# A change to a kernel

A Trainium2 kernel in raw Bass. Each change is traced through the code before it is run; then its result is given, and at the end why.

## The inputs

From the reference program:

~~~python
D_MODEL = 2048
BATCH = 1
SEQ = 256
DEPTH = 1
MIX_WIDTH = D_MODEL
HEAD_DIM = 128
DELTA_WIDTH = MIX_WIDTH // 2
N_DELTA_HEADS = DELTA_WIDTH // HEAD_DIM
DILATED_WIDTH = MIX_WIDTH - DELTA_WIDTH
N_DILATED_HEADS = DILATED_WIDTH // HEAD_DIM
DILATION_PAIRS = ((128, 1), (512, 4), (2048, 16))
N_BRANCH = 3
ATTN_BLOCK = 128
DELTA_CHUNK = 64
SHORT_CONV_WIDTH = 5
FFN_CONV_WIDTH = 3
D_FF = 5632
ROPE_THETA = 500000.0
ROT_DIM = HEAD_DIM // 4
NORM_EPS = 1e-6
NEG_INF = -1e30
PROJ_WIDTH = 4 * DELTA_WIDTH + 4 * N_DELTA_HEADS + 3 * N_BRANCH * DILATED_WIDTH
CTX_LEN = 256
GRID_W = 64
W_BRANCH = D_MODEL // 2
NA_HEADS = 16
NA_HEAD_DIM = W_BRANCH // NA_HEADS
NA_WIN_H = 8
NA_WIN_W = 16
POOL_WINDOWS = (2, 4, 8, 16)
POOL_GROUPS = len(POOL_WINDOWS)
POOL_GROUP_DIM = W_BRANCH // POOL_GROUPS
RWKV_HEAD_DIM = 64
RWKV_HEADS = W_BRANCH // RWKV_HEAD_DIM
RWKV_LORA = 64
RMS_EPS = 1e-6
LNX_EPS = 64e-5
NEG_INF_2 = -1e30
D_IN = int(sum(IN_SIZES))
def setup_inputs(seed=0):
    out = dict(first_inputs(seed))
    for name, value in second_inputs(seed + 1).items():
        if name != "x":
            out[name + "_2"] = value
    return out
def setup_inputs(seed=0):
    import zlib
    import numpy as np
    out = dict(_drawn_inputs(seed))
    spreads = {}
    factors = {'norm_mix_w': 3.861,
     'delta_norm_w': 6.03,
     'norm_ffn_w': 3.936,
     'norm_final_w': 2.72,
     'norm_g_2': 3.874,
     'b_mod_2': 3.989,
     'na_rpb_2': 200.0,
     'pool_scale_2': 17.894,
     'rw_w2_2': 8.0,
     'rw_k_k_2': 38.0,
     'rw_k_a_2': 4.713,
     'rw_lnx_g_2': 64.0,
     'rw_lnx_b_2': 200.0}
    for name, (base, spread) in spreads.items():
        noise = np.random.default_rng([zlib.crc32(name.encode()), seed]).standard_normal(out[name].shape)
        drawn = base * np.exp(spread * noise) if base else spread * noise
        out[name] = jnp.asarray(drawn.astype(out[name].dtype))
    for name, factor in factors.items():
        out[name] = (out[name] * factor).astype(out[name].dtype)
    return out
~~~

## The kernel

This version passes the check below. Parts that the changes do not touch are left out, as marked.

~~~python
import concourse.bass as bass
from concourse import mybir
import numpy as np
F32 = mybir.dt.float32
FR = mybir.dt.float32r
I32 = mybir.dt.int32
ACT = mybir.ActivationFunctionType
ALU = mybir.AluOpType
AX = mybir.AxisListType
P = 128
D = 2048
KT = D // P
T = 256
# ... lines 14 to 17 left out
CHUNK = 64
# ... lines 19 to 28 left out
        self.eng, self.sem, self.n, self.it, self.per = eng, sem, 0, None, 0
    def enter(self, it, per):
        self.it, self.per, self.base = it, per, self.n
# ... lines 32 to 48 left out
def at(p, add=0, div=1, mul=1):
    k, it, per = p
# ... lines 51 to 54 left out
    same = lambda n: s // n == t // n
# ... lines 56 to 71 left out
    inv = (500000.0 ** (-np.arange(0, 32, 2, dtype=np.float32) / np.float32(32))).astype(np.float32)
# ... lines 73 to 83 left out
    same = lambda n: s // n == t // n
# ... lines 85 to 97 left out
def pool_matrices():
    s, t = np.arange(T)[:, None], np.arange(T)[None, :]
    out = np.zeros((T, 4, T), np.float32)
    for g, win in enumerate((2, 4, 8, 16)):
        lo, hi = np.maximum(t - win // 2, 0), np.minimum(t + win // 2, T)
        out[:, g] = ((s >= lo) & (s < hi)) / (hi - lo).astype(np.float32) - (s == t)
    return out.reshape(TT, P, 4, T).transpose(1, 2, 0, 3)
def dilated_masks():
# ... lines 106 to 108 left out
    for b, (window, dil) in enumerate(((128, 1), (512, 4), (2048, 16))):
        half = window // (2 * dil)
        ok = ((q - k) % dil == 0) & (np.abs(q - k) <= half * dil)
# ... lines 112 to 114 left out
def program(nc, a, out):
    base = -(-nc.sbuf_base // 64) * 64
    sems, mem = {}, {}
    def S(name):
        if name not in sems:
            sems[name] = nc.alloc_semaphore(name)
        return sems[name]
# ... lines 122 to 134 left out
    one = lambda name: consts[:, cc[name][0]:cc[name][0] + 1]
# ... lines 136 to 150 left out
    sums = small[:, CUR + 144:CUR + 208].rearrange("p (k t d j) -> p k t d j", k=4, t=TT, d=2)
# ... lines 152 to 175 left out
    inv = lambda name, k: place(name, I0 + 4 * k, [P, 2, 4, P])
    Rr, Vn, Kt = inv("Rr", 6), inv("Vn", 7), inv("Kt", 8)
    sq = place("sq", I0, [P, KT, T])
    PS = nc.alloc_psum_tensor("banks", [P, 8, 512], F32)
    banks = [PS[:, i, :] for i in range(8)]
# ... lines 181 to 187 left out
    for name, per, trips in plan:
# ... lines 189 to 205 left out
    def project(pe, p, rhs, out_ap, tiles=KT, ready=None, middle=None):
# ... lines 207 to 209 left out
        for k in range(tiles):
            hi, lo = w_hi[:, s, k * P:(k + 1) * P], w_lo[:, s, k * P:(k + 1) * P]
# ... lines 212 to 216 left out
            last = nc.tensor.matmul(out_ap, lo, xh, start=False, stop=k == tiles - 1)
# ... lines 218 to 222 left out
    def wide_tile(out_ap, hi, lo, both, first_, last_):
        nc.tensor.matmul(out_ap, hi, both, start=first_, stop=False)
        return nc.tensor.matmul(out_ap[:, 0, :], lo, both[:, 0, :], start=False, stop=last_)
    def project_wide(pe, p, both, tiles=None):
# ... lines 227 to 229 left out
        for k in range(KT):
            if tiles:
                tiles(k)
            hi, lo = w_hi[:, s, k * P:(k + 1) * P], w_lo[:, s, k * P:(k + 1) * P]
            last = wide_tile(wide(p), hi, lo, both[:, :, k, :], k == 0, k == KT - 1)
        last.then_inc(S("panel_used"), 1)
    def project2(pe, p, rhs, bank, middle=None):
# ... lines 237 to 239 left out
        both = bank[:, :].rearrange("p (c t) -> p c t", c=2)
        for k in range(KT):
            hi, lo = w_hi[:, s, k * P:(k + 1) * P], w_lo[:, s, k * P:(k + 1) * P]
# ... lines 243 to 245 left out
            last = nc.tensor.matmul(both, lo, xh, start=False, stop=k == KT - 1)
# ... lines 247 to 261 left out
    two4 = lambda i, lo: PS[:, i:i + 2, lo:lo + T].rearrange("p d (m c) -> p d m c", c=CHUNK)
    by_dir = lambda t: t[:, :, :].rearrange("p (d m) c -> p d m c", d=2)
    def diag_blocks(o, left, right):
        for m in range(8):
            for c in range(2):
                last = nc.tensor.matmul(b8(o)[part(c), m, :], left[part(c), m, :], right[part(c), m, :], start=True, stop=True)
        return last
    def cross_blocks(o, lo, left, right):
        for m in range(4):
            for d in range(2):
                for q in range(2):
                    k = lo + m * CHUNK
                    last = nc.tensor.matmul(banks[o + d][part(q ^ d), k:k + CHUNK], left[part(q), 4 * d + m, :],
# ... lines 275 to 310 left out
    def inv_act(act, sg, F):
# ... lines 312 to 324 left out
        nc.scalar.copy(jBC[:, :, :, :].rearrange("p k d c -> p d k c"),
                       PS[:, 0:2, :].rearrange("p d (k c) -> p d k c", k=2)).then_inc(S("inv_act"), 1)
# ... lines 327 to 330 left out
        for l in range(3):
            act.wait_ge(S("inv_pe"), inv_at(INV_PE, sg, f"ya{l}"))
            nc.scalar.copy(jBC[:, 0], PS[:, 0:2, 0:T]).then_inc(S("inv_act"), 1)
# ... lines 334 to 337 left out
    def inv_dve(dve, ch, sg, F):
# ... lines 339 to 353 left out
        for l in range(3):
            dve.wait_ge(S("inv_pe"), inv_at(INV_PE, sg, f"ya{l}"))
# ... lines 356 to 418 left out
    def gates_pe(pe):
# ... lines 420 to 422 left out
        for k in range(KT):
            pe.wait_ge(S("xl_ready"), k + 1)
            hi, lo = w_hi[:, 0, k * P:(k + 1) * P], w_lo[:, 0, k * P:(k + 1) * P]
# ... lines 426 to 428 left out
            last = nc.tensor.matmul(pbank(p), lo, xh, start=False, stop=k == KT - 1)
# ... lines 430 to 468 left out
    def delta_pe(pe, it, fill):
# ... lines 470 to 508 left out
        for tau in range(2):
# ... lines 510 to 557 left out
            for j in range(4):
                for c in range(2):
                    for d in range(2):
                        ts = part(c ^ d)
                        last = nc.tensor.matmul(b4(d)[:, j, ts], state(tau, c)[:, d, j, :], qdec[:, d, j, ts],
                                                start=j == 0 and c == 0, stop=False, skip_group_check=True)
            last.then_inc(S("o_part"), 1)
            for c in range(2):
                pe.wait_ge(S("o_part"), n2(c + 1, 2))
                for j in range(4):
                    for d in range(2):
                        ts = part(c ^ d)
                        last = nc.tensor.matmul(b4(d)[:, j, ts], Vn[ts, c, j, :], QKT[ts, 4 * d + j, :],
                                                start=False, stop=c == 1, skip_group_check=True)
# ... lines 572 to 650 left out
    def delta_dve(dve, ch, it, fill):
# ... lines 652 to 801 left out
        nc.vector.scalar_tensor_tensor(mixed[:, it * 4:it * 4 + 4, :], PS[:, 0:4, 0:T], dnorm, Oacc[:, :, :],
# ... lines 803 to 898 left out
    def mix_pe(pe, seg):
        for n in range(MIX0[seg], MIX0[seg + 1]):
# ... lines 901 to 903 left out
            for q in range(4):
# ... lines 905 to 916 left out
                for k in range(4 * q, 4 * q + 4):
                    hi, lo = w_hi[:, s, k * P:(k + 1) * P], w_lo[:, s, k * P:(k + 1) * P]
# ... lines 919 to 921 left out
                    last = nc.tensor.matmul(pbank(p), lo, xh, start=False, stop=k == KT - 1)
                if q == 3:
                    last.then_inc(S("panel_used"), 1)
                if q == 2 and n > MIX0[seg] and n - 1 in MODS:
                    pe.wait_ge(S("proj_read"), at(mpanel(n - 1), 3))
                    nc.tensor.matmul(banks[6 + s][:, 384:386], modS[seg // 2][:, :], C("fold", 0, 2),
                                     start=False, stop=True, skip_group_check=True).then_inc(S("mod_folded"), 1)
# ... lines 929 to 944 left out
        bank = banks[6 + mpanel(n)[0] % 2]
        act.wait_ge(S("ev_ready"), n + 1)
        last = None
# ... lines 948 to 1010 left out
    def wout_tiles(pe, k0, k1):
        for j in range(2):
# ... lines 1013 to 1017 left out
            for k in range(k0, k1):
                hi, lo = w_hi[:, s, k * P:(k + 1) * P], w_lo[:, s, k * P:(k + 1) * P]
                last = wide_tile(wide(p), hi, lo, mx_two[:, :, k, :], k == 0, k == KT - 1)
# ... lines 1021 to 1083 left out
    def dil_act(act, fill):
        F = filler(fill)
        def swap(h, half):
            if half == 0 and h:
                act.wait_ge(S("roped"), h)
            if half == 0 and h < LAST:
                act.wait_ge(S(f"dil_loaded{h % 2}"), 32 * (h // 2 + 1))
            if half == 0 and h == LAST:
                act.wait_ge(S("ev_ready"), 9 * LAST + 6)
            r = slice(32 * half, 32 * half + 32)
            q = slice(32 - 32 * half, 64 - 32 * half)
# ... lines 1095 to 1135 left out
    def dil_dve(dve, ch, fill):
# ... lines 1137 to 1157 left out
        def at_most(k):
            left = iter(range(k))
            return lambda n=1: [F(1) for _ in range(n) if next(left, None) is not None]
# ... lines 1161 to 1341 left out
    def down_pe(pe):
        for g in range(KT * FT):
# ... lines 1344 to 1359 left out
            hi, lo = (w[:, s, (g % KT) * P:(g % KT + 1) * P] for w in (w_hi, w_lo))
            last = wide_tile(wide((c, None, 0)), hi, lo, h_two[:, :, kt, :], kt == 0, kt == FT - 1)
# ... lines 1362 to 1513 left out
    def na_half(pe, j, c, k0, k1):
        p = na_panel(0, j)
        s = p[0] % 2
        for k in range(k0, k1):
            if c == 0 and j == 0:
                pe.wait_ge(S("xk_ready"), KT + k + 1)
            hi, lo = w_hi[:, s, k * P:(k + 1) * P], w_lo[:, s, k * P:(k + 1) * P]
# ... lines 1521 to 1523 left out
            last = nc.tensor.matmul(o, lo, xk_hi(c, k), start=False, stop=k == KT - 1)
# ... lines 1525 to 1694 left out
    def pool_diff(act, g):
        act.wait_ge(S("pooled"), g + 1)
        nc.scalar.copy(PDF[:, :, :], PS[:, 1:3, 0:T]).then_inc(S("diff_copied"), 1)
# ... lines 1698 to 1757 left out
    rows = lambda k: slice(CHUNK * k, CHUNK * k + CHUNK)
# ... lines 1759 to 1879 left out
    def kv_pool(pool, k0, k1):
        for kt in range(k0, k1):
# ... lines 1882 to 1885 left out
            for h in range(2):
                for q in range(2):
                    c = q ^ h
                    pool.dma_start(vt_d[kt, h].rearrange("(b c t) v -> c t b v", b=8, c=2)[q], VS[u][rows(c), :, rows(h)]).then_inc(S("kv_stored"), 16)
# ... lines 1890 to 1897 left out
    for it_ in range(4):
        FILL += [("r", it_, j) for j in range(2)]
        for half in range(2):
            op = 2 * it_ + half
# ... lines 1902 to 1905 left out
            if half == 0:
# ... lines 1907 to 1918 left out
    def branch_tiles(p, b, o, k0, k1):
        s = p[0] % 2
        for k in range(k0, k1):
            c = (o * WT + k) * P
            hi, lo = w_hi[:, s, c:c + P], w_lo[:, s, c:c + P]
# ... lines 1924 to 1926 left out
            last = nc.tensor.matmul(wbank(p)[:, o, :], lo, xh, start=False, stop=k == WT - 1)
        return last
    def fill_pe(pe):
        for n in range(NF):
# ... lines 1931 to 1933 left out
            for q in range(4):
# ... lines 1935 to 1937 left out
                else:
                    for k in range(4 * q, 4 * q + 4):
                        hi, lo = w_hi[:, s, k * P:(k + 1) * P], w_lo[:, s, k * P:(k + 1) * P]
# ... lines 1941 to 1943 left out
                        last = nc.tensor.matmul(pbank(p), lo, xh, start=False, stop=k == KT - 1)
# ... lines 1945 to 1999 left out
        p = fpanel(n)
        g = GL[:, (3 * i + b) % 2]
        dve.wait_ge(S("panel_used"), at(p, 3))
        dve.wait_ge(S("proj_read"), at(p, 2))
        if b == 0:
            if i:
                dve.wait_ge(S("part_stored"), 16 * i)
            nc.vector.tensor_tensor(MG[:, :, :], wbank(p), g, ALU.mult).then_inc(S("proj_read"), 1)
        else:
            nc.vector.tensor_tensor(g, wbank(p), g, ALU.mult).then_inc(S("proj_read"), 1)
            dve.wait_ge(S("proj_read"), at(p, 3))
            nc.vector.tensor_tensor(MG[:, :, :], MG[:, :, :], g, ALU.add).then_inc(S("part_ready"), 1)
    def fill_dve(dve):
        for j in range(4 * NF):
            if j % 4 == 0 and j:
                fill_evict_dve(dve, j // 4 - 1)
            if j >= 4:
                dve_quarter(dve, j // 4 + 1, j % 4)
            yield
        fill_evict_dve(dve, NF - 1)
        dve_split(dve, fpanel(NF + 1))
    def fill_store(sp, n):
        if FILL[n] == ("branch", FILL[n][1], 1):
            i = FILL[n][1]
            sp.wait_ge(S("part_ready"), i + 1)
            sp.dma_start(part_d[i], MG[:, :, :]).then_inc(S("part_stored"), 16)
        if FILL[n][0] == "logit" and FILL[n][2:4] == (2, 1):
            i = FILL[n][1]
            sp.wait_ge(S("proj_read"), at(fpanel(n), 3))
            sp.dma_start(gate_d[i], GL[:, (3 * i + 2) % 2]).then_inc(S("gate_stored"), 16)
    NG = 16
    place8 = lambda name, kb: place(name, kb, [P, 8, CHUNK])
    iT, iA, iN, iX = (place8(n_, 64 + 2 * k) for k, n_ in enumerate(("iT", "iA", "iN", "iX")))
    iBC = place("iBC", 72, [P, 2, 2, T])
    iB, iC = (iBC[:, k].rearrange("p h (m c) -> p (h m) c", c=CHUNK) for k in range(2))
    iS = place("iS", 199, [P, 4, CHUNK])
    RH, U_, AakT = iC, place8("U_", 76), place8("AakT", 78)
    AR = place("AR", 92, [P, 2, 2, 4, CHUNK])
    TK = place("TK", 96, [P, 2, 2, 4, CHUNK])
    Vtok = place("Vtok", 100, [P, 2, 4, CHUNK])
    q4 = lambda name, kb: place(name, kb, [P, 4, P])
    LdE = q4("LdE", 102)
    LcE = (q4("Lc0", 104), q4("Lc1", 106))
    TmA = (q4("Tm0", 48), q4("Tm1", 50))
    AaKs, BTs = (q4("AaK0", 52), q4("AaK1", 186)), (q4("BT0", 54), q4("BT1", 162))
    XF = place8("XF", 80 + cc["chunk"][0] / 256)
    rtmp = place("rtmp", 94, [P, T])
    KIN = place("KIN", 56, [P, 2, 4, P])
    KDs = place("KDs", 62, [P, 2, T])
    Y_ = place("Y_", 196, [P, 2, T])
    WA = place("WA", 202, [P, 2, 2, P])
    St = [place(f"St{k}", kb, [P, 4, CHUNK]) for k, kb in enumerate((200, 201, 198))]
    SQy = place("SQy", 92, [P, 2, T])
    ELc = [s2(424 + 8 * k, 8).rearrange("p (m c) -> p m c", c=2) for k in range(2)]
    ct0 = cc["upto"][0]
    ctab = consts[:, ct0:ct0 + 8 * CHUNK]
    CT = lambda k: consts[:, ct0 + k * CHUNK:ct0 + (k + 1) * CHUNK]
    mask = lambda k, m: CT(k).rearrange("p (a c) -> p a c", a=1).to_broadcast([P, m, CHUNK])
    mask2 = lambda k, m: CT(k).rearrange("p (a b c) -> p a b c", a=1, b=1).to_broadcast([P, 2, m, CHUNK])
    b8 = lambda i: banks[i][:, :].rearrange("p (m c) -> p m c", m=8)
    pair = lambda i, lo, n: PS[:, i:i + 2, lo:lo + n]
    cur8 = lambda g: St[(g // 4 * 8 + g % 4 * 2) % 3]
    stv = lambda g, c: St[(2 * g + c) % 3]
    block_of = lambda d, tau: slice(P * (tau % 2 ^ d), P * (tau % 2 ^ d) + P)
    def along(ap, d):
        return ap if d == 0 else ap[:, :, ::-1]
    SLOTS = "ABCDEFGHIJ"
    def turns(i, slot):
        if slot not in SLOTS[:7] and i == NG:
            return 0
        return 1 if i in (0, NG) or (slot == "J" and i % 3 == 0) else 2
    mm_order, act_order, dve_order = [("wa", 0)], [("sigw", 0), ("sig", 0), ("exps", 0), ("kd", 0)], \
        [("s0", 0), ("cum", 0), ("t", 0), ("tilde", 0)]
    for i in range(NG + 1):
        b, s_ = i, i - 1
        it_, tau = divmod(b, 4)
        inv, st, nx = b < NG, s_ >= 0, b + 1 < NG
        late, last_, first_ = st and s_ % 4 >= 2, s_ % 4 == 3, st and s_ % 4 < 3
        back, back2, bonus = inv and tau == 0 and it_ > 0, inv and tau == 1 and it_ > 0, inv and tau == 3
        mm_order += [("n", b), ("pairs", b)] * inv + [("ap", s_, 0)] * st
        mm_order += [("u", s_, 0)] * st + [("s1", b)] * inv
        mm_order += [("ds", s_, 0)] * st + [("s2", b)] * inv
        mm_order += [("ap", s_, 1)] * st + [("s3", b)] * inv + [("wa", b + 1)] * nx
        mm_order += [("u", s_, 1)] * st + [("ys", s_)] * late + [("ya", b, 0)] * inv
        mm_order += [("ds", s_, 1)] * first_ + [("yb", b, 0)] * inv
        mm_order += [("y", s_)] * late + [("ya", b, 1)] * inv + [("bonus", it_)] * bonus
        mm_order += [("yb", b, 1), ("tok", b)] * inv
        mm_order += [("ya", b, 2)] * inv + [("ar", b)] * (inv and tau >= 2) + [("mean", it_ - 1)] * back
        mm_order += [("yb", b, 2), ("av", b)] * inv + [("var", it_ - 1)] * back
        act_order += [("n", b)] * inv + [("rh", s_, 0)] * st + [("std", it_ - 1)] * back2
        act_order += [("u", s_, 0)] * st + [("xs", b), ("b2", b)] * inv
        act_order += [("rh", s_, 1)] * st + [("sigw", b + 1)] * nx
        act_order += [("u", s_, 1)] * st + [("x", b, 0)] * inv + [("sig", b + 1)] * nx + [("bhi", it_ - 1)] * back2
        act_order += [("kd", b + 1)] * nx + [("x", b, 1)] * inv + [("exps", b + 1)] * nx + [("tok", b)] * inv
        act_order += [("x", b, 2)] * inv + [("sq", it_ - 1)] * back
        dve_order += [("a", b), ("x0", b), ("aak", b)] * inv + [("bonus_in", it_)] * bonus
        dve_order += [("state", s_, 0)] * st + [("x2", b), ("a4", b), ("x3", b)] * inv
        dve_order += [("epi", it_ - 1)] * back2 + [("y", b, 0)] * inv
        dve_order += [("xl", b, 0)] * inv + [("cum", b + 1), ("t", b + 1)] * nx + [("state", s_, 1)] * first_
        dve_order += [("s0", it_)] * back + [("blo", it_ - 1)] * back2
        dve_order += [("y", b, 1)] * inv + [("yacc", s_)] * late
        dve_order += [("xl", b, 1)] * inv + [("bonus", it_)] * bonus
        dve_order += [("y", b, 2)] * inv + [("ar", b)] * (inv and tau >= 2) + [("cent", it_ - 1)] * back
        dve_order += [("tilde", b + 1)] * nx + [("xl", b, 2)] * inv + [("varx", it_ - 1)] * back
        dve_order += [("rt", b + 1)] * (nx and (b + 1) % 4 >= 2)
    mm_order += [("mean", 3), ("var", 3)]
    act_order += [("sq", 3), ("std", 3), ("bhi", 3)]
    dve_order += [("cent", 3), ("varx", 3), ("epi", 3), ("blo", 3)]
    mm, aa, vv = Marks(mm_order), Marks(act_order), Marks(dve_order)
    def rw_pe(pe, fill):
        def F(n=1):
            for _ in range(n):
                next(fill, None)
        def wa(g):
            it_ = g // 4
            pe.wait_ge(S("wa_loaded"), 16 * (it_ + 1))
            for d in range(2):
                src_ = (LW, LWr)[d]
                n0 = ((256, 384, 0, 128)[g % 4], 128 * (g % 4))[d]
                for j in range(2):
                    for r, b in ((slice(0, 64), 0), (slice(64, 128), 1)):
                        last = nc.tensor.matmul(b4(b)[:, 2 * d + j, :], WA[r, d, j, :], src_[r, n0:n0 + P],
                                                start=True, stop=True)
            last.then_inc(S("rw_mm"), 1)
            mm.here("wa", g)
        def means(it_):
            pe.wait_ge(S("rw_dve"), vv("yacc", 4 * it_ + 3))
            for j in range(2):
                last = nc.tensor.matmul(banks[0][:, j * T:(j + 1) * T], C("pairs"), Y_[:, j, :], start=True, stop=True)
            last.then_inc(S("rw_mm"), 1)
            mm.here("mean", it_)
        def variances(it_):
            pe.wait_ge(S("rw_act"), aa("sq", it_))
            for j in range(2):
                last = nc.tensor.matmul(banks[1][:, j * T:(j + 1) * T], C("pairs"), SQy[:, j, :], start=True, stop=True)
            last.then_inc(S("rw_mm"), 1)
            mm.here("var", it_)
        def crossed(o, lo, left, right):
            for m in range(4):
                for h in range(2):
                    for q in range(2):
                        k = lo + m * CHUNK
                        last = nc.tensor.matmul(banks[o + h][rows(q ^ h), k:k + CHUNK], left[rows(q), 4 * h + m, :],
                                                right(q, 4 * h + m), start=True, stop=True)
            return last
        def level_a(b, l):
            pe.wait_ge(S("rw_dve"), vv("xl", b, l - 1) if l else vv("x3", b))
            crossed(4, 0, iN, lambda q, m: iX[rows(q), m, :])
            crossed(4, T, iX, lambda q, m: CT(7)[rows(q), :]).then_inc(S("rw_mm"), 1)
            mm.here("ya", b, l)
        def level_b(b, l):
            pe.wait_ge(S("rw_act"), aa("x", b, l))
# ... lines 2152 to 2163 stand in the diff
        def solved(g, c):
            pe.wait_ge(S("rw_act"), aa("rh", g, c))
# ... lines 2166 to 2173 stand in the diff
        def state_step(g, c):
            o = lambda h, m: banks[c][rows(h), T + m * CHUNK:T + (m + 1) * CHUNK]
            pe.wait_ge(S("rw_act"), aa("tok", g))
            for m in range(4):
                for h in range(2):
                    q = rows(c ^ h)
                    nc.tensor.matmul(o(h, m), TK[q, h, 1, m, :], Vtok[q, h, m, :], start=m == 0, stop=False, skip_group_check=True)
            pe.wait_ge(S("rw_act"), aa("u", g, c))
            for m in range(4):
                for h in range(2):
                    q = rows(c ^ h)
                    last = nc.tensor.matmul(o(h, m), TK[q, h, 0, m, :], U_[q, 4 * h + m, :], start=False, stop=True,
                                            skip_group_check=True)
            last.then_inc(S("rw_mm"), 1)
            mm.here("ds", g, c)
        out_y = lambda h, c, m: banks[2 + c][rows(h), m * CHUNK:(m + 1) * CHUNK]
        pe.wait_ge(S("lora_ready"), 1)
        pe.wait_ge(S("kk_root"), WT)
        wa(0)
        pe.wait_ge(S("whole_ready"), 5)
        F(4)
        v_turn(pe, WT - 1)
        F(4)
        for i in range(NG + 1):
            b, s_ = i, i - 1
            it_, tau = divmod(b, 4)
            inv, st, nx = b < NG, s_ >= 0, b + 1 < NG
            late = st and s_ % 4 >= 2
            back = inv and tau == 0 and it_ > 0
            AT_, BT_, AaK = (t_[b % 2] for t_ in (TmA, BTs, AaKs))
            if inv:
                pe.wait_ge(S("rw_dve"), vv("tilde", b))
                if b:
                    pe.wait_ge(S("rw_dve"), vv("xl", b - 1, 2))
# ... lines 2208 to 2214 stand in the diff
                if s_ > 0 and (s_ - 1) % 4 < 3:
                    pe.wait_ge(S("rw_dve"), vv("state", s_ - 1, 1))
                if it_ and tau == 0:
                    pe.wait_ge(S("rw_dve"), vv("bonus", it_ - 1))
                if it_ and tau == 1:
                    pe.wait_ge(S("rw_dve"), vv("varx", it_ - 1))
                for k, left in enumerate((BT_, AaK)):
                    for m in range(4):
# ... lines 2223 to 2229 stand in the diff
            if st:
                with_state(s_, 0)
            F(turns(i, "A"))
            if st:
                solved(s_, 0)
            if inv:
                pe.wait_ge(S("rw_dve"), vv("a", b))
                crossed(4, 0, iT, lambda q, m: iA[rows(q), m, :])
                crossed(4, T, iA, lambda q, m: iT[rows(q), m, :]).then_inc(S("rw_mm"), 1)
                mm.here("s1", b)
            F(turns(i, "B"))
            if inv:
                pe.wait_ge(S("rw_dve"), vv("aak", b))
            if st:
                state_step(s_, 0)
            if inv:
                pe.wait_ge(S("rw_act"), aa("b2", b))
                pe.wait_ge(S("rw_dve"), vv("x0", b))
                crossed(4, 0, iB, lambda q, m: iX[rows(q), m, :] if m < 4 else iS[rows(q), m - 4, :])
                crossed(4, T, iC, lambda q, m: iB[rows(q), m, :]).then_inc(S("rw_mm"), 1)
                mm.here("s2", b)
            F(turns(i, "C"))
            if st:
                with_state(s_, 1)
            if inv:
                pe.wait_ge(S("rw_dve"), vv("a4", b))
                for m in range(8):
                    for c in range(2):
                        last = nc.tensor.matmul(b8(4)[rows(c), m, :], iT[rows(c), m, :], iX[rows(c), m, :], start=True, stop=True)
                last.then_inc(S("rw_mm"), 1)
                mm.here("s3", b)
            if nx:
                wa(b + 1)
            F(turns(i, "D"))
            if st:
                solved(s_, 1)
            if late:
                for k in range(2):
                    for m in range(4):
                        for h in range(2):
                            last = nc.tensor.matmul(out_y(h, k, m), stv(s_, k)[rows(h), m, :], LcE[s_ % 2][rows(h), m, rows(k)],
                                                    start=m == 0, stop=False, skip_group_check=True)
                last.then_inc(S("rw_mm"), 1)
                mm.here("ys", s_)
            if inv:
                level_a(b, 0)
            F(turns(i, "E"))
            if st and s_ % 4 < 3:
                if nx:
                    pe.wait_ge(S("rw_act"), aa("sig", b + 1))
                state_step(s_, 1)
            if inv:
                level_b(b, 0)
            F(turns(i, "F"))
            if late:
                pe.wait_ge(S("rw_act"), aa("u", s_, 1))
                pe.wait_ge(S("rw_dve"), vv("ar", s_))
                pe.wait_ge(S("rw_mm"), mm("ys", s_))
                for k, right in ((1, None), (0, U_)):
                    for m in range(4):
                        for h in range(2):
                            for c in range(2):
                                q = rows(c ^ h)
                                v = Vtok[q, h, m, :] if right is None else right[q, 4 * h + m, :]
                                last = nc.tensor.matmul(out_y(h, c, m), v, AR[q, h, k, m, :], start=False, stop=k == 0,
                                                        skip_group_check=True)
                last.then_inc(S("rw_mm"), 1)
                mm.here("y", s_)
            if inv:
                level_a(b, 1)
            if inv and tau == 3:
                pe.wait_ge(S("rw_dve"), vv("bonus_in", it_))
                if nx:
                    pe.wait_ge(S("rw_act"), aa("sig", b + 1))
                for j in range(2):
                    last = nc.tensor.matmul(banks[0][:, j * T:(j + 1) * T], C("pairs"), KDs[:, j, :], start=True, stop=True)
                last.then_inc(S("rw_mm"), 1)
                mm.here("bonus", it_)
            F(turns(i, "G"))
            if not inv:
                continue
            level_b(b, 1)
            if late:
                pe.wait_ge(S("rw_dve"), vv("yacc", s_))
            elif st:
                pe.wait_ge(S("rw_act"), aa("u", s_, 1))
            for k, left in enumerate((BT_, AaK)):
                for m in range(4):
                    o = k * T + m * CHUNK
                    for h in range(2):
                        for c in range(2):
                            last = nc.tensor.matmul(banks[2 + h][rows(c ^ h), o:o + CHUNK], left[rows(h), m, rows(c)],
                                                    CT(7)[rows(h), :], start=True, stop=True)
            last.then_inc(S("rw_mm"), 1)
            mm.here("tok", b)
            F(turns(i, "H"))
            level_a(b, 2)
            if tau >= 2:
                pe.wait_ge(S("rw_act"), aa("tok", b))
                pe.wait_ge(S("rw_dve"), vv("rt", b))
                for k, left in enumerate((BT_, AaK)):
                    for m in range(4):
                        o = k * T + m * CHUNK
                        for h in range(2):
                            for c in range(2):
                                last = nc.tensor.matmul(banks[2 + h][rows(c ^ h), o:o + CHUNK], left[rows(h), m, rows(c)],
                                                        LcE[b % 2][rows(h), m, rows(c)], start=True, stop=True)
                last.then_inc(S("rw_mm"), 1)
                mm.here("ar", b)
            if back:
                means(it_ - 1)
            F(turns(i, "I"))
            level_b(b, 2)
            pe.wait_ge(S("vt_loaded"), 64 * (b + 1))
            if tau >= 2:
# ... lines 2345 to 2355 stand in the diff
                variances(it_ - 1)
            F(turns(i, "J"))
        means(3)
        F()
        variances(3)
        for _ in fill:
            pass
    def rw_act(act, fill):
        def F(n=1):
            for _ in range(n):
                next(fill, None)
        def sigmoids(g, k):
            it_ = g // 4
            if k == 0:
                act.wait_ge(S("rw_mm"), mm("wa", g))
            for m in range(4):
                d, j = divmod(m, 2)
                col = (2 * it_ + j) * 2 + d
                last = nc.scalar.activation((LdE, AaKs[g % 2])[k][:, m, :], b4(k)[:, m, :], ACT.Sigmoid,
                                            bias=(W0P, A0P)[k][:, col:col + 1])
            last.then_inc(S("rw_act"), 1)
            aa.here(("sigw", "sig")[k], g)
        def exps(g):
            Tm, Lc = TmA[g % 2], LcE[g % 2]
            act.wait_ge(S("rw_dve"), vv("cum", g))
            nc.scalar.activation(LdE[:, :, :], Lc[:, :, :], ACT.Exp, scale=-DECAY)
            nc.scalar.activation(Tm[:, :, :], Tm[:, :, :], ACT.Exp, scale=DECAY)
            nc.scalar.activation(Lc[:, :, :], Lc[:, :, :], ACT.Exp, scale=DECAY).then_inc(S("rw_act"), 1)
            aa.here("exps", g)
        def key_scale(g):
            it_, AaK = g // 4, AaKs[g % 2]
            act.wait_ge(S("rw_dve"), vv("t", g))
            for j in range(2):
                kd = AaK[:, j::2, :]
                col = 2 * it_ + j
                last = nc.scalar.activation(kd, kd, ACT.Identity, scale=KAP[:, col:col + 1], bias=KAI[:, col:col + 1])
            last.then_inc(S("rw_act"), 1)
            aa.here("kd", g)
        def squares(it_):
            act.wait_ge(S("rw_dve"), vv("cent", it_))
            nc.scalar.activation(SQy[:, :, :], Y_[:, :, :], ACT.Square).then_inc(S("rw_act"), 1)
            aa.here("sq", it_)
        def roots(it_):
            act.wait_ge(S("rw_dve"), vv("varx", it_))
            nc.scalar.activation(SQy[:, :, :], SQy[:, :, :], ACT.Sqrt).then_inc(S("rw_act"), 1)
            aa.here("std", it_)
        def highs(it_):
# ... lines 2403 to 2415 stand in the diff
            nc.scalar.copy(iBC[:, 0], pair(4, T, T)).then_inc(S("rw_act"), 1)
            aa.here("x", b, l)
        act.wait_ge(S("kv_stored"), 96 * (WT - 1))
        sigmoids(0, 0)
        F()
        v_mirror(act, WT - 1)
        sigmoids(0, 1)
        F()
        k_mirror(act, WT - 1)
        v_copy(act, WT - 1)
        exps(0)
        key_scale(0)
        F(6)
        act.wait_ge(S("kv_stored"), 96 * WT)
        for i in range(NG + 1):
            b, s_ = i, i - 1
            it_, tau = divmod(b, 4)
            inv, st, nx = b < NG, s_ >= 0, b + 1 < NG
            back, back2 = inv and tau == 0 and it_ > 0, inv and tau == 1 and it_ > 0
            if inv:
                act.wait_ge(S("rw_mm"), mm("n", b))
                nc.scalar.copy(iN[:, :, :].rearrange("p (h m) c -> p h (m c)", h=2), pair(4, 0, T)).then_inc(S("rw_act"), 1)
                aa.here("n", b)
            if st:
                right_side(s_, 0)
            if back2:
                roots(it_ - 1)
            F(turns(i, "A"))
            if st:
                solution(s_, 0)
            if inv:
                act.wait_ge(S("rw_dve"), vv("x0", b))
                nc.scalar.copy(iS[0:CHUNK, :, :], iX[CHUNK:P, 4:8, :])
                nc.scalar.copy(iS[CHUNK:P, :, :], iX[0:CHUNK, 4:8, :]).then_inc(S("rw_act"), 1)
                aa.here("xs", b)
                act.wait_ge(S("rw_mm"), mm("s1", b))
                nc.scalar.copy(iBC[:, :, :, :].rearrange("p k h c -> p h k c"),
                               PS[:, 4:6, :].rearrange("p h (k c) -> p h k c", k=2)).then_inc(S("rw_act"), 1)
                aa.here("b2", b)
            F(turns(i, "B"))
            F(turns(i, "C"))
            if st:
                right_side(s_, 1)
            if nx:
                sigmoids(b + 1, 0)
            F(turns(i, "D"))
            if st:
                solution(s_, 1)
            if inv:
                turned(b, 0)
            if nx:
                sigmoids(b + 1, 1)
            if back2:
                highs(it_ - 1)
            F(turns(i, "E"))
            F(turns(i, "F"))
            if nx:
                key_scale(b + 1)
            if inv:
                turned(b, 1)
            F(turns(i, "G"))
            if nx:
                exps(b + 1)
            if not inv:
                continue
            act.wait_ge(S("rw_mm"), mm("tok", b))
            nc.scalar.copy(TK[:, :, :, :, :].rearrange("p h k m c -> p h (k m c)"), pair(2, 0, 512)).then_inc(S("rw_act"), 1)
            aa.here("tok", b)
            F(turns(i, "H"))
            turned(b, 2)
            F(1)
            if back:
                squares(it_ - 1)
            F(turns(i, "I") - 1)
            F(turns(i, "J"))
        F()
        F()
        squares(3)
        F()
        F()
# ... lines 2496 to 2499 left out
    def rw_dve(dve, ch, fill):
# ... lines 2501 to 2503 left out
        def scans(g):
            dve.wait_ge(S("rw_act"), aa("sigw", g))
            if g >= 2:
                dve.wait_ge(S("rw_mm"), mm("ys", g - 2) if (g - 2) % 4 >= 2 else mm("ap", g - 2, 1))
# ... lines 2508 to 2511 left out
        def exclusive(g):
            Tm, Lc = TmA[g % 2], LcE[g % 2]
            nc.vector.tensor_tensor(Tm[:, :, :], Lc[:, :, :], LdE[:, :, :], ALU.subtract).then_inc(S("rw_dve"), 1)
            vv.here("cum", g)
        def rates(g):
            dve.wait_ge(S("rw_act"), aa("sig", g))
# ... lines 2518 to 2520 left out
        def b_tilde(g):
            dve.wait_ge(S("rw_dve"), vv("t", g))
            dve.wait_ge(S("rw_act"), aa("exps", g))
            nc.vector.tensor_tensor(BTs[g % 2][:, :, :], BTs[g % 2][:, :, :], LdE[:, :, :], ALU.mult)
        def keys(g):
            dve.wait_ge(S("rw_act"), aa("kd", g))
# ... lines 2527 to 2538 left out
        def a_tilde(g):
            Tm, Lc = TmA[g % 2], LcE[g % 2]
# ... lines 2541 to 2571 left out
        def inverse_root(it_, j):
            if j == 0:
                dve.wait_ge(S("rw_act"), aa("std", it_))
# ... lines 2575 to 2587 left out
        def lows(it_):
            dve.wait_ge(S("rw_act"), aa("bhi", it_))
# ... lines 2590 to 2593 left out
        p4 = lambda i, lo: pair(i, lo, T).rearrange("p h (m c) -> p h m c", c=CHUNK)
# ... lines 2595 to 2602 left out
        def masked(b, l):
            dve.wait_ge(S("rw_mm"), mm("ya", b, l))
            nc.vector.tensor_tensor(h4(iA), p4(4, 0), mask2(4 + l, 4), ALU.mult).then_inc(S("rw_dve"), 1)
            vv.here("y", b, l)
        def joined(b, l):
            dve.wait_ge(S("rw_mm"), mm("yb", b, l))
            nc.vector.tensor_tensor(h4(XF if l == 2 else iX), p4(4, 0), h4(iX), ALU.add).then_inc(S("rw_dve"), 1)
# ... lines 2610 to 2625 left out
        for i in range(NG + 1):
            b, s_ = i, i - 1
            it_, tau = divmod(b, 4)
            inv, st, nx = b < NG, s_ >= 0, b + 1 < NG
            late = st and s_ % 4 >= 2
            back, back2 = inv and tau == 0 and it_ > 0, inv and tau == 1 and it_ > 0
            if inv:
                dve.wait_ge(S("rw_mm"), mm("pairs", b))
                ch(nc.vector.tensor_tensor(h4(iT), p4(0, 0), mask2(0, 4), ALU.mult))
                dve.wait_ge(S("rw_act"), aa("n", b))
# ... lines 2636 to 2639 left out
                nc.vector.tensor_tensor(h4(AakT), p4(0, T), mask2(2, 4), ALU.mult).then_inc(S("rw_dve"), 1)
# ... lines 2641 to 2653 left out
            if st:
# ... lines 2655 to 2681 left out
            if st and s_ % 4 < 3:
# ... lines 2683 to 2691 left out
            if late:
                dve.wait_ge(S("rw_mm"), mm("y", s_))
                for d in range(2):
                    y = pair(2, 2 * d * CHUNK, 2 * CHUNK).rearrange("p c (j t) -> p c j t", j=2)
# ... lines 2696 to 2720 left out
            if tau >= 2:
                dve.wait_ge(S("rw_mm"), mm("ar", b))
                nc.vector.tensor_tensor(AR[:, :, :, :, :].rearrange("p h w m c -> p h (w m) c"),
                                        pair(2, 0, 512).rearrange("p h (m c) -> p h m c", c=CHUNK), mask2(3, 8),
# ... lines 2725 to 2756 left out
    def rw_pool(pool):
# ... lines 2758 to 2765 left out
        def values_in(g):
            it_, tau = divmod(g, 4)
            for d in range(2):
                n0 = ((256, 384, 0, 128)[tau], 512 + 128 * tau)[d]
                for h in range(2):
                    pool.dma_start(Vtok[:, h, 2 * d:2 * d + 2, :],
# ... lines 2772 to 2805 left out
    def tail_pe(pe):
        pe.wait_ge(S("rw_dve"), vv("blo", 2))
        for op in range(WT):
# ... lines 2809 to 2817 left out
            for k0, k1 in ((0, WT - 2), (WT - 2, WT)):
                if k0:
                    pe.wait_ge(S("rw_dve"), vv("blo", 3))
                for o in range(2):
                    for k in range(k0, k1):
                        c = (o * WT + k) * P
                        hi, lo = w_hi[:, s, c:c + P], w_lo[:, s, c:c + P]
# ... lines 2825 to 2827 left out
                        last = nc.tensor.matmul(first_out(o), lo, xh, start=False, stop=k == WT - 1)
# ... lines 2829 to 2925 left out
        for name, per, trips in plan:
# ... lines 2927 to 2989 left out
    def _(act):
# ... lines 2991 to 3004 left out
        rw_act(act, fill_act(act))
# ... lines 3006 to 3057 left out
def host_arrays(i):
# ... lines 3059 to 3083 left out
    rows = lambda v: np.broadcast_to(v.reshape(1, -1), (P, v.size))
    small = [per_channel(i["norm_mix_w"][0]), per_channel(i["norm_ffn_w"][0]), per_channel(i["norm_final_w"]), cw,
             rows(np.concatenate([i["a_log_fwd"][0], i["a_log_bwd"][0]])),
             rows(np.concatenate([i["dt_bias_fwd"][0], i["dt_bias_bwd"][0]])),
# ... lines 3088 to 3135 left out
~~~

## The check

Each version is built for the chip and then run in the instruction-level simulator with its race detector on. The run must end, and the outputs must be finite and agree with the reference within bounds. A version can fail by a data race, a semaphore race, a deadlock, NaN or inf, wrong values, a read of memory that it has not written, or a refusal by the build. The simulator fills memory that was never written with NaN and refuses most reads of bytes that still belong to an earlier tile.

## Change 1, to the kernel above

~~~diff
--- before.py
+++ after.py
@@ -2152,12 +2152,15 @@
             pe.wait_ge(S("rw_dve"), vv("y", b, l))
             crossed(4, 0, iB, lambda q, m: iA[rows(q), m, :]).then_inc(S("rw_mm"), 1)
             mm.here("yb", b, l)
+        def right_of(half, h, m, lo):
+            k = lo + (2 * h + m // 2) * CHUNK
+            return banks[2 + m % 2][rows(half), k:k + CHUNK]
         def with_state(g, c):
             pe.wait_ge(S("rw_mm"), mm("av", g))
             pe.wait_ge(S("rw_dve"), vv("state", g, 0) if c else vv("state", g - 1, 1) if g % 4 else vv("s0", g // 4))
             for m in range(4):
                 for h in range(2):
-                    last = nc.tensor.matmul(banks[2 + h][rows(c ^ h), m * CHUNK:(m + 1) * CHUNK], TmA[g % 2][rows(h), m, rows(c)],
+                    last = nc.tensor.matmul(right_of(c ^ h ^ m & 1, h, m, 0), TmA[g % 2][rows(h), m, rows(c)],
                                             stv(g, c)[rows(h), m, :], start=False, stop=True, skip_group_check=True)
             last.then_inc(S("rw_mm"), 1)
             mm.here("ap", g, c)
@@ -2166,8 +2169,8 @@
             pe.wait_ge(S("rw_dve"), vv("xl", g, 2))
             for m in range(4):
                 for h in range(2):
-                    q, k = rows(c ^ h), 4 * h + m
-                    last = nc.tensor.matmul(banks[2 + h][q, T + m * CHUNK:T + (m + 1) * CHUNK], XF[q, k, :], RH[q, k, :],
+                    q, k = rows(c ^ h ^ m & 1), 4 * h + m
+                    last = nc.tensor.matmul(right_of(c ^ h, h, m, T), XF[q, k, :], RH[q, k, :],
                                             start=True, stop=True)
             last.then_inc(S("rw_mm"), 1)
             mm.here("u", g, c)
@@ -2208,7 +2211,7 @@
                 for m in range(4):
                     for h in range(2):
                         for c in range(2):
-                            last = nc.tensor.matmul(banks[4 + h][rows(c ^ h), m * CHUNK:(m + 1) * CHUNK], AT_[rows(h), m, rows(c)],
+                            last = nc.tensor.matmul(banks[4 + h][rows(c ^ h ^ m & 1), m * CHUNK:(m + 1) * CHUNK], AT_[rows(h), m, rows(c)],
                                                     BT_[rows(h), m, rows(c)], start=True, stop=True)
                 last.then_inc(S("rw_mm"), 1)
                 mm.here("n", b)
@@ -2223,7 +2226,8 @@
                         o = k * T + m * CHUNK
                         for h in range(2):
                             for c in range(2):
-                                last = nc.tensor.matmul(banks[h][rows(c ^ h), o:o + CHUNK], left[rows(h), m, rows(c)],
+                                half = rows(c ^ h if k else c ^ h ^ m & 1)
+                                last = nc.tensor.matmul(banks[h][half, o:o + CHUNK], left[rows(h), m, rows(c)],
                                                         AT_[rows(h), m, rows(c)], start=True, stop=True)
                 last.then_inc(S("rw_mm"), 1)
                 mm.here("pairs", b)
@@ -2345,11 +2349,12 @@
                 pe.wait_ge(S("rw_dve"), vv("ar", b))
             else:
                 pe.wait_ge(S("rw_act"), aa("tok", b))
-            for m in range(4):
+            for i_ in range(2):
                 for h in range(2):
-                    for q in range(2):
-                        last = nc.tensor.matmul(banks[2 + h][rows(q), m * CHUNK:(m + 1) * CHUNK], AakT[rows(q), 4 * h + m, :],
-                                                Vtok[rows(q), h, m, :], start=m == 0, stop=False, skip_group_check=True)
+                    for m in (2 * i_, 2 * i_ + 1):
+                        for q in range(2):
+                            last = nc.tensor.matmul(right_of(q ^ m & 1, h, m, 0), AakT[rows(q), 4 * h + m, :], Vtok[rows(q), h, m, :],
+                                                    start=i_ == h == 0, stop=False, skip_group_check=True)
             last.then_inc(S("rw_mm"), 1)
             mm.here("av", b)
             if back:
@@ -2403,13 +2408,14 @@
             act.wait_ge(S("rw_dve"), vv("epi", it_))
             nc.scalar.copy(b_hi[:, 2 * WT + 2 * it_:2 * WT + 2 * it_ + 2, :], Y_[:, :, :]).then_inc(S("rw_act"), 1)
             aa.here("bhi", it_)
+        by_parity = lambda ap: ap.rearrange("p (k b) c -> p b k c", b=2)
         def right_side(g, c):
             act.wait_ge(S("rw_mm"), mm("ap", g, c))
-            nc.scalar.copy(iBC[:, 1], pair(2, 0, T)).then_inc(S("rw_act"), 1)
+            nc.scalar.copy(by_parity(iC), PS[:, 2:4, 0:T].rearrange("p b (k c) -> p b k c", c=CHUNK)).then_inc(S("rw_act"), 1)
             aa.here("rh", g, c)
         def solution(g, c):
             act.wait_ge(S("rw_mm"), mm("ys", g) if c and g % 4 >= 2 else mm("u", g, c))
-            nc.scalar.copy(U_[:, :, :].rearrange("p (h m) c -> p h (m c)", h=2), pair(2, T, T)).then_inc(S("rw_act"), 1)
+            nc.scalar.copy(by_parity(U_[:, :, :]), PS[:, 2:4, T:2 * T].rearrange("p b (k c) -> p b k c", c=CHUNK)).then_inc(S("rw_act"), 1)
             aa.here("u", g, c)
         def turned(b, l):
             act.wait_ge(S("rw_dve"), vv("y", b, l))
~~~

### Trace

1. The hunks, in order.
 - `right_of(half, h, m, lo)` is new: bank `2 + m % 2`, rows `half`, columns from `lo + (2*h + m//2)*64`.
 - `with_state` ("ap") now writes through it, half `c ^ h ^ m & 1`, `lo` 0, `start=False`.
 - `solved` ("u") reads `XF` and `RH` at half `c ^ h ^ m & 1` and writes half `c ^ h`, `lo` T, `start=True`.
 - "n" puts its output in banks 4 and 5 at half `c ^ h ^ m & 1`.
 - "pairs" does the same in banks 0 and 1 for `k == 0`; `k == 1` keeps `c ^ h`.
 - "av" has a new loop order, writes half `q ^ m & 1`, and has `start=i_ == h == 0`.
 - `right_side` and `solution` copy banks 2 and 3 to `iC` and `U_` through `by_parity`. No semaphore or count changes.

2. Expressions and names. In Python `&` binds tighter than `^`, so the half is c^h^(m&1), always 0 or 1. The largest column from `right_of` is T + (2+1)*64 + 64 = 512, the end of a 2 KiB bank. `right_of` is defined in `rw_pe` before its calls, and `by_parity` in `rw_act` before the loop that calls its users. `i_` differs from `i` and `it_`. This closes.

3. Do the copies put blocks under the old index 4h+m? `by_parity` splits the index as (k b) with b=2, so index = 2k+b. PSUM bank 2+b, block k holds b = m%2 and k = 2h+m//2. That gives 2(2h+m//2)+m%2 = 4h+m. For h=1, m=3: bank 3, block 3, index 7. `iC` is `iBC[:, 1]` merged to `(h m)`, which is contiguous, so the split is legal. Both sides are partition plus three dims, fp32, on ScalarE, which reads PSUM. This closes.

4. Does the inverse keep the halves straight? `iT` (pairs, k=0) and `iN` (n) both hold chunk c at c^h^(m&1). The later `crossed` calls map rows q to rows q^h for each index separately. For odd m the two chunks merely exchange labels through the whole chain, and `iS` swaps halves of 4..7 whatever the label. `XF` therefore ends at half c^h^(m&1), which is what `solved` reads. The table `CT` holds one mask applied alike at h=0 and h=1, where the chunks already sat in opposite halves; its contents are in lines left out, but this use shows it does not depend on the chunk.

5. Right-hand side and consumers. "av" reads `AakT[rows(q)]` with q = c^h, as `pairs` k=1 still writes, and `Vtok` at the same q. It writes half c^h^(m&1). `with_state` writes that same half, bank and block, and `RH` read by `solved` agrees. `solved` returns to half c^h, so `U_[q, 4*h+m]` in `state_step` and in the late "y" finds chunk c at q = c^h. The routing is right.

6. Could two row tiles hit one bank and half together? In "av", row tile q writes bank 2 half q and bank 3 half q^1, so each bank-half has one row tile. In `with_state` at c=0, bank 2 half h has row tile h; bank 3 half h^1 has row tile h. In `solved`, bank 2 half x is fed by rows x and bank 3 half x by rows x^1. Within each call the relation is one to one. "av" to "ap" is separated by `pe.wait_ge(S("rw_mm"), mm("av", g))`, and "ap" to "u" by the wait on "rh". This closes.

7. Start flags inside "av". `start` is true for i_=0, h=0: m=0 gives bank 2 halves 0 and 1, m=1 gives bank 3 halves 1 and 0. Each bank-half is started once, first, and the remaining writes are `start=False` to other columns, whose bits are clear, so they overwrite. After "av" columns 0..255 of both banks hold the A·V term with bits set on both halves. This is sound by itself.

8. What lies between "av" and its last accumulation? For block g=0 the order on the PE is "av"(0), then in trip 1 `with_state(0, 0)`, `solved(0, 0)`, `state_step`, s2, `with_state(0, 1)`, `solved(0, 1)`. The question is which bits `solved(0, 0)` clears with `start=True`. The Trainium skill's PSUM page states that such a matmul clears the written bits of the whole 2 KiB bank on the quadrants it writes, whatever columns it covers.

9. Old layout: `solved(g, 0)` wrote bank 2+h, rows(h): bank 2 half 0, bank 3 half 1. `with_state(g, 1)` then wrote bank 2+h, rows(1^h): bank 2 half 1, bank 3 half 0. Those are disjoint, so the chunk 1 bits survived and the addition held.

10. New layout: `solved(g, 0)` calls `right_of(c ^ h, h, m, T)`. With h=0, m=0..3: banks 2 and 3, half 0. With h=1: banks 2 and 3, half 1. All four bank-halves get a `start=True`, so all bits for columns 0..255 are cleared too. `with_state(0, 1)` then writes with `start=False`: h=0, m=0 goes to bank 2 half 1, block 0; h=1, m=0 to bank 2 half 0, block 2. The bits there are clear, so each matmul overwrites. The `AakT`·`Vtok` term of chunk 1 is lost.

11. Does anything restore the bits? Between `solved(0, 0)` and `with_state(0, 1)`, `state_step(0, 0)` writes `banks[c]`, bank 0, and "s1" and "s2" write banks 4 and 5. No matmul there writes banks 2 or 3. The same order holds in a middle trip (s_=7) and, without s1 and s2, in the last (s_=15). The Trainium skill also says no error is raised for this.

12. Effect. `right_side(g, 1)` copies only A·state to `RH`; `U_` for chunk 1 then lacks its key-value term in all 16 blocks. It enters the state through `state_step(g, 1)` and late outputs through "y". For g=0, c=1 the entire value coupling inside the chunk vanishes. All data remains written and finite.

13. Waits are unchanged and buffers keep their order, so neither a race nor a hang stands out. Whether a group check on the unskipped `solved` matmuls objects to still open groups cannot be told from the printed lines. The fault of steps 8 to 12 occurs on every schedule; the forecast is finite but wrong values.

Verdict before the run: it gives wrong values (chance of passing: 5 in 100).

### Result

The version failed with a data race.

~~~text
PsumBankConflict: PSUM bank conflict (core 0): PE WRITE(banks) and the earlier PE WRITE(banks) both use PSUM bank 3, partitions 0-31, and nothing orders them: the earlier instruction is PE instruction #18117 and engine PE is only synchronized with PE instructions through #18061. PSUM collision: two Tensor Engine matmuls from different row tiles (stationary operands at SBUF partitions 64 and 0, tiling mode 64x64) write the same PSUM bank quadrant (partitions 0-63 and 0-63) without ordering. The PE array runs different row tiles of one tiling mode concurrently; on trn2 this is NRT error 1004 (PSUM_COLLISION) at 4 or more fp32 columns per matmul and silently wrong sums at 1-2 columns.
Prior Instruction I-20923 :  PE Matmult out=[dt.float32@banks_set+1984:[[4096, 64], [1, 64]]] in=[dt.float32@iBC_167_set+66496:[[1024, 64], [1, 64]], dt.float32@XF_183_set+33216:[[512, 64], [1, 64]]] start_tensor_calc=True stop_tensor_calc=True tile_size=(64, 64) tile_position=(64, 0)  update:S[rw_mm]++1
Current Instruction I-20932 :  PE Matmult out=[dt.float32@banks_set+1536:[[4096, 64], [1, 64]]] in=[dt.float32@Lc0_175_set+64:[[512, 64], [1, 64]], dt.float32@St2_191_set:[[256, 64], [1, 64]]] start_tensor_calc=True stop_tensor_calc=False tile_size=(64, 64) tile_position=(0, 0) 
~~~

## Trying a fix

The prior instruction is `solved(g, 1)`, h=1, m=3: 1984 - 1536 = 448 is bank 3, half 0, from row tile 64. The current one is "ys", k=1, h=0, m=0: bank 3, half 0, row tile 0. The parity layout made the half and row tile opposite in bank 3; before, both were 0. Step 6 missed this pair, and nothing waits between them. "ys" must wait for "u": one PE wait there keeps the layout. Steps 8 to 12 also hold: `start=True` in `solved(g, 0)` clears the chunk 1 bits of "av". The starts of "av" already clear all four bank-halves, and the two `solved` calls write disjoint half-column blocks above T, once each. `start=False` therefore overwrites there and keeps the bits below T.

~~~diff
--- before.py
+++ after.py
@@ -2172,5 +2172,5 @@
                     q, k = rows(c ^ h ^ m & 1), 4 * h + m
                     last = nc.tensor.matmul(right_of(c ^ h, h, m, T), XF[q, k, :], RH[q, k, :],
-                                            start=True, stop=True)
+                                            start=False, stop=True, skip_group_check=True)
             last.then_inc(S("rw_mm"), 1)
             mm.here("u", g, c)
@@ -2269,4 +2269,5 @@
                 solved(s_, 1)
             if late:
+                pe.wait_ge(S("rw_mm"), mm("u", s_, 1))
                 for k in range(2):
                     for m in range(4):
~~~

The wait counts an increment that PE has already issued, so it cannot hang, and it orders every "u" write before "ys". With `start=False` the "av" bits survive until `with_state(g, 1)` adds to them. Between "av" and `solved(g, 1)` no printed matmul touches banks 2 or 3 apart from "ap" and "u". The remaining risk is a left-out line that uses those banks or depends on the half of a chunk. Chance of passing: 88 in 100.

The patched version passed the check.

The pass bears out the two edits together; the patched version was not run on a chip. The wait cures the collision by requiring completion of "u" before "ys". It gives up the overlap between them, also for bank 2, where the row tiles already agree, so a wait before only the k=1 half would do. The run did not test `start=False` alone, so the lost chunk 1 term stays an argument from the printed lines.

## Why change 1 failed

Different row tiles of one tiling mode may not write one PSUM bank × quadrant at once, and issue order on the PE does not order them. The message states this, and so does the Trainium skill's PSUM page. Before the change `solved` read and wrote the same half `q`, and "ys" reads and writes half h, so equal bank-halves meant equal row tiles. A chip is exposed too: at 64 columns the page gives error 1004. Whether these two overlap there was not run.

The trace in hindsight. Step 6 asked the deciding question, "Could two row tiles hit one bank and half together?", and closed it after testing calls one by one and the pairs "av"–"ap" and "ap"–"u". It had already found that in `solved` "bank 3 half x" is fed "by rows x^1". It never took the next writer of banks 2 and 3, the late block with `out_y = lambda h, c, m: banks[2 + c][rows(h), ...]`, where half h is fed by rows h. The printed code shows that no wait on "u" stood between. Step 13, "neither a race nor a hang stands out", inherits the gap.

Steps 8 to 12 follow the skill's zero-region rule soundly; they describe a second fault, which is not the one reported.

To carry over. When a change moves a matmul's operand half or output half, check the row tile of every earlier and later writer of the same PSUM bank and quadrant in the same tiling mode, across calls, and find a completion wait, direct or through another engine, or an explicit drain, between any two that differ.
